# A change to a kernel

A Trainium2 kernel in raw Bass. Each change is traced through the code before it is run; then its result is given, and at the end why.

## The inputs

From the reference program:

~~~python
D_MODEL = 1024
BATCH = 1
SEQ = 2048
DEPTH = 1
D_MIX = D_MODEL
DN_WIDTH = D_MIX // 2
DN_HEADS = 4
DN_HEAD_DIM = DN_WIDTH // DN_HEADS
DN_CONV = 4
DN_CHUNK = 64
CF_WIDTH = D_MIX - DN_WIDTH
CF_KERNEL = 31
IN_COLS = 4 * DN_WIDTH + 2 * DN_HEADS + 2 * CF_WIDTH
N_GROUPS = 8
EXPERTS_PER_GROUP = 8
N_EXPERTS = N_GROUPS * EXPERTS_PER_GROUP
TOP_K = 2
D_EXPERT = D_MODEL // 2
MOE_BLOCK = 128
EPS = 1e-6
N_MOD = 6
kernel_name = "hybrid_deltanet_conformer_hmoe_block"
F32 = jnp.float32
_drawn_inputs = setup_inputs
def setup_inputs(seed: int = 0) -> dict:
    key = jax.random.key(seed)
    ks = jax.random.split(key, 32)
    L, D = DEPTH, D_MODEL
    nrm = lambda k, shape, s: jax.random.normal(k, shape, F32) * s
    gain = lambda k, shape: 1.0 + 0.02 * jax.random.normal(k, shape, F32)
    dt = jnp.exp(jax.random.uniform(ks[7], (L, DN_HEADS), F32) * (math.log(0.1) - math.log(1e-3)) + math.log(1e-3))
    return {
        "x": nrm(ks[0], (BATCH, SEQ, D), 1.0),
        "c": nrm(ks[1], (BATCH, D), 1.0),
        "w_ada": nrm(ks[2], (L, D, N_MOD * D), 0.5 * D ** -0.5),
        "b_ada": nrm(ks[3], (L, N_MOD * D), 0.02),
        "norm_pre_mix": gain(ks[4], (L, D)),
        "norm_post_mix": gain(ks[5], (L, D)),
        "w_in": nrm(ks[6], (L, D, IN_COLS), D ** -0.5),
        "dn_conv_w": nrm(ks[8], (L, DN_CONV, 3 * DN_WIDTH), DN_CONV ** -0.5),
        "dn_a_log": jnp.log(jax.random.uniform(ks[9], (L, DN_HEADS), F32, 1.0, 16.0)),
        "dn_dt_bias": dt + jnp.log(-jnp.expm1(-dt)),
        "dn_norm_w": gain(ks[10], (L, DN_HEAD_DIM)),
        "cf_pw1_b": nrm(ks[11], (L, 2 * CF_WIDTH), 0.02),
        "cf_dw_w": nrm(ks[12], (L, CF_KERNEL, CF_WIDTH), CF_KERNEL ** -0.5),
        "cf_dw_b": nrm(ks[13], (L, CF_WIDTH), 0.02),
        "cf_ln_w": gain(ks[14], (L, CF_WIDTH)),
        "cf_ln_b": nrm(ks[15], (L, CF_WIDTH), 0.02),
        "w_out": nrm(ks[16], (L, D_MIX, D), D_MIX ** -0.5),
        "norm_pre_ffn": gain(ks[17], (L, D)),
        "norm_post_ffn": gain(ks[18], (L, D)),
        "w_router_group": nrm(ks[19], (L, D, N_GROUPS), D ** -0.5),
        "b_router_group": nrm(ks[20], (L, N_GROUPS), 0.01),
        "w_router_expert": nrm(ks[21], (L, D, N_EXPERTS), D ** -0.5),
        "b_router_expert": nrm(ks[22], (L, N_EXPERTS), 0.01),
        "w_gate": nrm(ks[23], (L, N_EXPERTS, D, D_EXPERT), D ** -0.5),
        "w_up": nrm(ks[24], (L, N_EXPERTS, D, D_EXPERT), D ** -0.5),
        "w_down": nrm(ks[25], (L, N_EXPERTS, D_EXPERT, D), D_EXPERT ** -0.5),
    }
def setup_inputs(seed=0):
    import zlib
    import numpy as np
    out = dict(_drawn_inputs(seed))
    spreads = {}
    factors = {'cf_ln_b': 2.693, 'norm_post_ffn': 8.0, 'b_router_expert': 2.887}
    for name, (base, spread) in spreads.items():
        noise = np.random.default_rng([zlib.crc32(name.encode()), seed]).standard_normal(out[name].shape)
        drawn = base * np.exp(spread * noise) if base else spread * noise
        out[name] = __import__('jax').numpy.asarray(drawn.astype(out[name].dtype))
    for name, factor in factors.items():
        out[name] = (out[name] * factor).astype(out[name].dtype)
    return out
~~~

## The kernel

This version passes the check below. Parts that the changes do not touch are left out, as marked.

~~~python
from contextlib import ExitStack
import numpy as np
import concourse.bass as bass
from concourse import mybir
from concourse.alu_op_type import AluOpType as ALU
P = 128
SEQ, D = 2048, 1024
NCH = SEQ // P
KD = D // P
HEADS, HD = 4, 128
DNW = HEADS * HD
CFW = D - DNW
# ... lines 13 to 17 left out
LEVELS = 7
NG, EPG = 8, 8
NE = NG * EPG
NR = NG + NE
DE = 512
KE = DE // P
EPS = 1e-6
# ... lines 25 to 34 stand in the diff
AXX = mybir.AxisListType.X
CH_C, CH_NPRE, CH_NFFN = 0, KD, 2 * KD
CH_DNW = 3 * KD
CH_CFB = CH_DNW + QKVG * DNT
CH_CFW = CH_CFB + 2 * CFG
CH_DWB = CH_CFW + CFG * CFT
CH_LNW, CH_LNB = CH_DWB + CFG, CH_DWB + 2 * CFG
CH_COLS = CH_DWB + 3 * CFG
C_ID, C_UI, C_US, C_LS, C_ONE, C_LV = 0, 1, 2, 3, 4, 5
C_MATS = 5 + LEVELS
R_ADA, R_NPM, R_NPF = 0, 6 * D, 7 * D
R_DNN = 8 * D
# ... lines 47 to 52 left out
def build_setup(nc, ctx, t, dram):
    with ExitStack() as own:
        def sb(name, shape, dt=F32):
            return own.enter_context(nc.sbuf_tensor(name, shape, dt))
        def sem(name):
            return t.ctx.enter_context(nc.semaphore(name))
        mod = sb("mod", [P, 6 * D])
# ... lines 60 to 62 left out
        g2 = sb("g2", [P, D])
        cols = sb("modcols", [P, 4, KD])
        pa = [own.enter_context(nc.psum_tensor(f"ada_ps{s}", [P, 512], F32)) for s in range(2)]
        pt = [own.enter_context(nc.psum_tensor(f"modT_ps{s}", [P, KD, P], F32)) for s in range(2)]
        params_in, rows_in, w_in_loaded = sem("params_in"), sem("rows_in"), sem("w_in_loaded")
        wa_in = [sem("wa_in0"), sem("wa_in1")]
        c_silu, c_spread, ada_ps, ada_added = sem("c_silu"), sem("c_spread"), sem("ada_ps"), sem("ada_added")
        modT_ps, modT_read, tail, decay_exp = sem("modT_ps"), sem("modT_read"), sem("setup_tail"), sem("decay_exp")
        g2_out = sem("g2_out")
        NA = 6 * D // 512
        COLS = (0, 1, 3, 4)
        block = own.enter_context(nc.Block())
        @block.sync
        def _(sp):
            sp.dma_start(t.chp[:], dram["chp"]).then_inc(params_in, 16)
            sp.dma_start(t.cst[:], dram["cst"]).then_inc(params_in, 16)
# ... lines 79 to 87 left out
        def _(act):
# ... lines 89 to 92 left out
            act.dma_start(mod[:], row(R_ADA, 6 * D)).then_inc(rows_in, 16)
            act.dma_start(t.G1[:], row(R_NPM, D)).then_inc(rows_in, 16)
            act.dma_start(g2[:], row(R_NPF, D)).then_inc(rows_in, 16)
# ... lines 96 to 107 left out
        def _(pe):
# ... lines 109 to 117 left out
            for q, m in enumerate(COLS):
                if q >= 2:
                    pe.wait_ge(modT_read, q - 1)
                for k in range(KD):
                    part = mod[:, m * D:(m + 1) * D]
                    part = part[:, k * P:(k + 1) * P] if m < 3 else part.rearrange("p (q k) -> p k q", k=KD)[:, k, :]
                    mm = pe.transpose(pt[q % 2][:, k, :], part, t.cst[:, C_ID, :])
                mm.then_inc(modT_ps, 1)
        @block.vector
        def _(dve):
# ... lines 128 to 135 left out
            dve.scalar_tensor_tensor(t.G1[:], t.G1[:], ROOT_D, mod[:, 2 * D:3 * D], ALU.mult, ALU.mult).then_inc(tail, 1)
            dve.scalar_tensor_tensor(g2[:], g2[:], ROOT_D, mod[:, 5 * D:6 * D], ALU.mult, ALU.mult).then_inc(tail, 1)
# ... lines 138 to 148 left out
            dve.tensor_scalar(t.dnn[:], t.dnn[:], float(HD) ** 0.5, None, ALU.mult)
# ... lines 150 to 152 left out
def build_mixer(nc, t, dram):
    sems = []
    with ExitStack() as own:
        def sb(name, shape, dt=F32):
            return own.enter_context(nc.sbuf_tensor(name, shape, dt))
        def sem(name):
            sems.append(nc.alloc_semaphore(name))
            return sems[-1]
        xin = sb("xin", [P, D])
        junk = sb("junk", [P, D], BF16)
        hT = sb("hT", [P, KD, P])
# ... lines 164 to 171 left out
        h2n = sb("h2n", [P, D])
        sq = cv[:, 0:2 * HEADS, :]
        x1 = sb("x1", [P, D])
# ... lines 175 to 196 left out
        def ps(name, shape):
            return own.enter_context(nc.psum_tensor(name, shape, F32))
        wide = ps("wide_ps", [P, D])
# ... lines 200 to 205 left out
        (x_loaded, x_ss, x_var, x_rstd, xn_ready, xnT_ps, hT_ready) = map(sem, (
            "x_loaded", "x_ss", "x_var", "x_rstd", "xn_ready", "xnT_ps", "hT_ready"))
        (cfa_ps, cfb_ps, q_ps, k_ps, v_ps, z_ps, ba_ps) = map(sem, (
            "cfa_ps", "cfb_ps", "q_ps", "k_ps", "v_ps", "z_ps", "ba_ps"))
        (cfa_evac, cfb_evac, q_evac, k_evac, v_evac, z_evac) = map(sem, (
            "cfa_evac", "cfb_evac", "q_evac", "k_evac", "v_evac", "z_evac"))
        halo_dn, halo_cf, glu_done, cf_tap, dn_tap, z_ready = map(sem, (
            "halo_dn", "halo_cf", "glu_done", "cf_tap", "dn_tap", "z_ready"))
        (ba_biased, ba_neg, ba_exp, ba_ln, beta_den, softplus, g_ready, gU_ready, dec_ps, gates_ps,
         dec_exp, gates_exp, EU_ready, nbe_ready) = map(sem, (
            "ba_biased", "ba_neg", "ba_exp", "ba_ln", "beta_den", "softplus", "g_ready", "gU_ready",
            "dec_ps", "gates_ps", "dec_exp", "gates_exp", "EU_ready", "nbe_ready"))
        (qkv_act, qk_sq, kv_ps, ssq_ps, ssn_ready, rqk_ready, khat_ready, bv_ready, kw_ready, kdec_ready,
         khatT_ps, khatT_ready, kk_ps, attn_ps, KT_ready, attnT_ready) = map(sem, (
# ... lines 220 to 222 left out
        mask_done, p1_ps, p_ready, tp_ps, t_ready, pn_ps, n_ready = map(sem, (
            "mask_done", "p1_ps", "p_ready", "tp_ps", "t_ready", "pn_ps", "n_ready"))
        (wT_ps, nwT_ready, oS_ps, vn_ps, vn_ready, oa_ps, dS_ps, S_decayed, S_ready, o_step, o_ss, o_rs,
         o_gated, oT_ps, oT_ready) = map(sem, (
            "wT_ps", "nwT_ready", "oS_ps", "vn_ps", "vn_ready", "oa_ps", "dS_ps", "S_decayed", "S_ready",
            "o_step", "o_ss", "o_rs", "o_gated", "oT_ps", "oT_ready"))
        (mean_ps, xc_ready, xc_sq, var_ps, lnr_var, lnr_ready, lnd_ready, lnr_ps, cfn_ready, cf_ready) = map(sem, (
            "mean_ps", "xc_ready", "xc_sq", "var_ps", "lnr_var", "lnr_ready", "lnd_ready", "lnr_ps", "cfn_ready",
            "cf_ready"))
        (xr_loaded, mix_ps, mix_ss, mix_var, mix_rstd, mix_normed, x1_ready, x1_ss, x1_var, x1_rstd,
         h2n_ready, x1_out, h2n_out, h2T_ps, h2T_ready, lg_ps, lg_ready, lg_out, pstep, consts_set) = map(sem, (
# ... lines 234 to 236 left out
        ident = t.cst[:, C_ID, :]
# ... lines 238 to 240 left out
        def chunk(ap, i):
            return ap[bass.ds(i, 1)].rearrange("o p d -> (o p) d")
        ITEMS = ((COL_CFA, 1, cfa_ps, v_evac, 0), (COL_CFB, 0, cfb_ps, z_evac, 0),
                 (0, 1, q_ps, cfa_evac, 1), (DNW, 0, k_ps, cfb_evac, 1), (2 * DNW, 1, v_ps, q_evac, 1))
        block = own.enter_context(nc.Block())
        @block.sync
        def _(sp):
# ... lines 248 to 264 left out
            with sp.Fori(0, NCH - 2) as i:
# ... lines 266 to 275 left out
        def _(pe):
# ... lines 277 to 283 left out
            def project(j, first, last):
                for g in range(first, last):
# ... lines 286 to 290 left out
                    for k in range(KD):
                        mm = pe.matmul(pj[bank][:, g % 4, :], t.win[:, k, col + (g % 4) * P:col + (g % 4 + 1) * P],
                                       hT[:, k, :], start=(k == 0), stop=(k == KD - 1))
                    if g % 4 == 3:
                        mm.then_inc(written, 1)
            def project_z(j):
                pe.wait_ge(k_evac, j + 1)
                for k in range(KD):
                    mm = pe.matmul(pj[0][:].rearrange("p a b -> p (a b)"), hT[:, k, :], t.win[:, k, COL_Z:COL_Z + DNW],
# ... lines 300 to 302 left out
                if not isinstance(j, int) or j > 1:
                    pe.wait_ge(lg_ready, j - 1)
                for k in range(KD):
                    mm = pe.matmul(m_ba, hT[:, k, :], t.win[:, k, COL_BA:COL_BA + 2 * HEADS],
                                   start=(k == 0), stop=(k == KD - 1))
                mm.then_inc(ba_ps, 1)
            def decays(j):
                pe.wait_ge(gU_ready, j + 1)
                pe.wait_ge(oT_ready, j)
                pe.matmul(b7[:], t.cst[:, C_LS, :], gU[:], start=True, stop=True).then_inc(dec_ps, 1)
                pe.matmul(m_gate[:, 0:4], t.cst[:, C_UI, :], g4, start=True, stop=True)
                pe.matmul(m_gate[:, 4:8], t.cst[:, C_LS, :], g4, start=True, stop=True)
                pe.matmul(m_gate[:, 8:12], t.cst[:, C_ONE, :], g4, start=True, stop=True).then_inc(gates_ps, 1)
            def keys(i):
# ... lines 317 to 326 left out
                for h in range(2 * HEADS):
                    mm = pe.matmul(m_ssq[:, h:h + 1], sq[:, h, :], t.cst[:, C_ONE, 0:1], start=True, stop=True)
                mm.then_inc(ssq_ps, 1)
            def ln_mean(i):
                pe.wait_ge(cf_tap, CFT * (i + 1))
                pe.wait_ge(ssn_ready, i + 1)
                for g in range(CFG):
                    mm = pe.matmul(m_mean, t.cst[:, C_ONE, :], cvf[:, g, :], start=(g == 0), stop=(g == CFG - 1))
                mm.then_inc(mean_ps, 1)
            def ln_var(i):
                pe.wait_ge(xc_sq, i + 1)
                for g in range(CFG):
                    mm = pe.matmul(m_var, lnsq[:, g, :], t.cst[:, C_ONE, 0:1], start=(g == 0), stop=(g == CFG - 1))
                mm.then_inc(var_ps, 1)
            def ln_spread(i):
                pe.wait_ge(lnd_ready, i + 1)
                pe.matmul(m_lnr, t.cst[:, C_ONE, :], lnd, start=True, stop=True).then_inc(lnr_ps, 1)
# ... lines 344 to 402 left out
            def project_out(i, first, last):
                if first:
# ... lines 405 to 408 left out
                for half in range(2):
                    for k in range(first, last):
                        mm = pe.matmul(wide[:, half * 512:(half + 1) * 512], mixT[:, k, :],
                                       t.wout[:, k, half * 512:(half + 1) * 512], start=(k == HEADS), stop=(k == HEADS - 1))
                if not first:
# ... lines 414 to 426 left out
            def turn(i, before, front, ahead):
# ... lines 428 to 438 left out
                if before:
# ... lines 440 to 443 left out
                for l in range(LEVELS):
# ... lines 445 to 454 left out
                    if before and l == 2:
# ... lines 456 to 459 left out
                if ahead:
# ... lines 461 to 473 left out
            with pe.Fori(1, NCH - 2) as i:
# ... lines 475 to 480 left out
        def _(act):
# ... lines 482 to 485 left out
            def front_hT(j):
                act.wait_ge(xnT_ps, j + 1)
                act.wait_ge(ba_ps, j)
                for k in range(KD):
                    ins = act.activation(hT[:, k, :], pj[1 - k // 4][:, k % 4, :], ACT.Identity, bias=t.B1[:, k:k + 1],
# ... lines 491 to 570 left out
            def turn(i, before, front, ahead):
                j = i + 1
                if before:
# ... lines 574 to 578 left out
                if before:
# ... lines 580 to 585 left out
                if ahead:
# ... lines 587 to 593 left out
                if ahead:
# ... lines 595 to 615 left out
            with act.Fori(1, NCH - 2) as i:
# ... lines 617 to 623 left out
        def _(pool):
            def rsqrt_row(src, mid, dst, after, var, done, j):
                pool.wait_ge(after, j + 1)
                pool.tensor_tensor(mid, src, eps_d, ALU.add).then_inc(var, 1)
                pool.wait_ge(var, j + 1)
                pool.tensor_tensor(dst, mid, hp[:, 0:1], ALU.pow).then_inc(done, 1)
# ... lines 630 to 636 left out
            def front_gU(j):
                pool.wait_ge(g_ready, j + 1)
                pool.wait_ge(p1_ps, LEVELS * j)
                pool.tensor_tensor(gU[:], over_heads(t.cst[:, C_UI, :], HEADS), over_cols(g4, P),
                                   ALU.mult).then_inc(gU_ready, 1)
            def front_EU(j):
                pool.wait_ge(dec_exp, j + 1)
                pool.tensor_tensor(EU[:], EU[:], over_heads(t.cst[:, C_UI, :], HEADS), ALU.mult).then_inc(EU_ready, 1)
# ... lines 645 to 655 left out
            def mask(i, l):
# ... lines 657 to 661 left out
                pool.tensor_tensor(Kl[l % 2][:], KT[:], over_heads(t.cst[:, C_LV + l, :], HEADS),
# ... lines 663 to 686 left out
            pool.memset(eps_d, D * EPS)
# ... lines 688 to 692 left out
            def turn(i, before, front, ahead):
                j = i + 1
                if before:
                    rsqrt_row(ss1, v1, rs1, mix_ss, mix_var, mix_rstd, i - 1)
                keys(i)
                if before:
# ... lines 699 to 706 left out
                if ahead:
# ... lines 708 to 720 left out
            with pool.Fori(1, NCH - 2) as i:
# ... lines 722 to 727 left out
        def _(dve):
# ... lines 729 to 745 left out
            def cf_rounds(j, first, last):
                for r in range(first, last):
# ... lines 748 to 857 left out
            def output(i):
# ... lines 859 to 872 left out
                dve.tensor_reduce(oss, o2[:], AXX, ALU.add).then_inc(o_ss, 1)
            def gate(i):
# ... lines 875 to 895 left out
            o2_ready, o_scaled = sem("o2_ready"), sem("o_scaled")
            def turn(i, before, front, ahead):
# ... lines 898 to 901 left out
                if before:
# ... lines 903 to 907 left out
                if before:
# ... lines 909 to 911 left out
                for l in range(LEVELS):
# ... lines 913 to 924 left out
                    if l == 3 and before:
# ... lines 926 to 928 left out
                if ahead:
# ... lines 930 to 936 left out
                gate(i)
# ... lines 938 to 958 left out
            with dve.Fori(1, NCH - 2) as i:
                turn(i, True, True, True)
            turn(NCH - 2, True, True, False)
            turn(NCH - 1, True, False, False)
            post(NCH - 1)
            h2(NCH - 1)
# ... lines 965 to 980 stand in the diff
            return own.enter_context(nc.sbuf_tensor(name, shape, dt))
        def sem(name):
            return t.ctx.enter_context(nc.semaphore(name))
        lg = sb("lg_all", [P, NCH, NR])
        ids0 = sb("ids0", [P, NCH, 2], I32)
        io8 = sb("io8", [P, 2, NG])
        iop = sb("iop", [P, 1])
        gm, gs, m1, m2, ix, ew, dk = (sb(n, [P, NCH]) for n in ("gm", "gs", "m1", "m2", "ix", "ew", "dk"))
        ge, eq, ohg, sel, oh1, oh2, sel2 = (sb(n, [P, NCH, NG]) for n in ("ge", "eq", "ohg", "sel", "oh1", "oh2", "sel2"))
        M1, M2, MM, CC, V = (sb(n, [P, NCH, NG, EPG]) for n in ("M1", "M2", "MM", "CC", "V"))
        tot, keyrow, cmp_, perm, base_of, diag, base = (
            sb(n, [P, NE]) for n in ("tot", "keyrow", "cmp", "perm", "base_of", "base_diag", "base"))
# ... lines 993 to 999 stand in the diff
        rk = own.enter_context(nc.psum_tensor("rank_ps", [P, NCH * NE], F32))
        ip = own.enter_context(nc.psum_tensor("info_ps", [P, 512], F32))
        cb = own.enter_context(nc.psum_tensor("count_ps", [P, 512], F32))
        cn, ccol, nbr, basr = cb[:, 0:NE], cb[0:NE, NE:NE + 1], cb[:, 2 * NE:3 * NE], cb[:, 3 * NE:4 * NE]
        loaded, step, shifted, gexp, need_e2, e2, m_ready, rank_ps, perm_ready, order_ps, diag_ready, base_ps = map(
            sem, ("route_in", "route_step", "group_shifted", "group_exp", "gap_ready", "gap_exp", "choices_ready",
# ... lines 1006 to 1011 stand in the diff
            sp.dma_start(lg[:], dram["lg"].rearrange("t p e -> p t e")).then_inc(loaded, 16)
            sp.dma_start(ids0[:], dram["ids"]).then_inc(loaded, 16)
            sp.dma_start(io8[:], dram["io8"]).then_inc(loaded, 16)
            sp.dma_start(iop[:], dram["iop"]).then_inc(loaded, 16)
# ... lines 1016 to 1027 stand in the diff
            pool.wait_ge(filled, 16)
            pool.wait_ge(dest_ready, 2)
            for n in range(NCH):
                for k in range(2):
                    pool.indirect_dma_start(
                        out=dram["table"], out_offset=bass.IndirectOffsetOnAxis(ap=dest[:, n, k:k + 1], axis=0),
                        in_=ids0[:, n, k:k + 1].bitcast(U32), in_offset=None).then_inc(scattered, 16)
            pool.wait_ge(scattered, 16 * 2 * NCH)
        @block.scalar
        def _(act):
            act.wait_ge(shifted, 1)
# ... lines 1039 to 1044 stand in the diff
            mmv = MM[:].rearrange("p t g e -> p (t g e)")
            ccv = CC[:].rearrange("p t g e -> p (t g e)")
            pe.matmul(cn, t.cst[:, C_ONE, :], tot[:], start=True, stop=True)
            pe.matmul(ccol, tot[:], t.cst[:, C_ONE, 0:1], start=True, stop=True).then_inc(rank_ps, 1)
            for half in range(2):
                c = slice(half * 512, half * 512 + 512)
                pe.matmul(rk[:, c], t.cst[:, C_US, :], mmv[:, c], start=True, stop=False)
                mm = pe.matmul(rk[:, c], t.cst[:, C_ONE, :], ccv[:, c], start=False, stop=True)
            mm.then_inc(rank_ps, 1)
# ... lines 1054 to 1059 stand in the diff
        def _(dve):
            count = [0]
            def then(ins):
                count[0] += 1
                ins.then_inc(step, 1)
                dve.wait_ge(step, count[0])
            def onehot(values, top, out):
                then(dve.tensor_tensor(eq[:], values, over_cols(top, NG), ALU.is_equal))
                then(dve.scalar_tensor_tensor(eq[:], eq[:], -64.0, over_heads(io8[:, 1, :], NCH), ALU.mult, ALU.add))
                then(dve.tensor_reduce(ix[:], eq[:], AXX, ALU.min))
# ... lines 1070 to 1073 left out
            then(dve.tensor_reduce(gm[:], G, AXX, ALU.max))
# ... lines 1075 to 1078 left out
            then(dve.tensor_reduce(sel[:], V[:].rearrange("p t g e -> p t e g"), AXX, ALU.add))
            then(dve.tensor_reduce(m1[:], sel[:], AXX, ALU.max))
            onehot(sel[:], m1[:], oh1[:])
            then(dve.scalar_tensor_tensor(sel2[:], oh1[:], -1e30, sel[:], ALU.mult, ALU.add))
            then(dve.tensor_reduce(m2[:], sel2[:], AXX, ALU.max))
# ... lines 1084 to 1092 left out
                              ALU.add).then_inc(m_ready, 1)
            dve.wait_ge(rank_ps, 1)
            then(dve.scalar_tensor_tensor(keyrow[:], cn, float(NE), rkc[:, 0:NE], ALU.mult, ALU.add))
            then(dve.scalar_tensor_tensor(keycol[0:NE, :], ccol, float(NE), rkc[0:NE, 2 * NE:], ALU.mult, ALU.add))
            then(dve.tensor_scalar(nbi[0:NE, :], ccol, float(HB - 1), None, ALU.add))
            then(dve.tensor_scalar(nbi[0:NE, :], nbi[0:NE, :], 6, None, ALU.logical_shift_right))
# ... lines 1099 to 1121 stand in the diff
            v3 = V[:].rearrange("p t g e -> p t (g e)")
            then(dve.tensor_tensor(v3, rk[:].rearrange("p (t e) -> p t e", t=NCH), over_heads(base[:], NCH), ALU.add))
            for k, M in enumerate((M1, M2)):
                then(dve.tensor_tensor(M[:], M[:], V[:], ALU.mult))
                then(dve.tensor_reduce(dk[:], M[:].rearrange("p t g e -> p t (g e)"), AXX, ALU.add))
                then(dve.tensor_copy(di[:], dk[:]))
                then(dve.tensor_scalar(rowi[:], di[:], HB - 1, None, ALU.bitwise_and))
                then(dve.tensor_scalar(stepi[:], di[:], SIDE - 1, None, ALU.bitwise_and))
                then(dve.tensor_scalar(stepi[:], stepi[:], 6, None, ALU.logical_shift_right))
                then(dve.tensor_scalar(di[:], di[:], 13, None, ALU.logical_shift_right))
                then(dve.scalar_tensor_tensor(rowi[:], di[:], float(HB), rowi[:], ALU.mult, ALU.add))
                dve.scalar_tensor_tensor(dest[:, :, k], rowi[:], float(STEPS + 2), stepi[:], ALU.mult,
                                         ALU.add).then_inc(dest_ready, 1)
                dve.wait_ge(dest_ready, k + 1)
            dve.wait_ge(gexp, 1)
            then(dve.tensor_reduce(gs[:], ge[:], AXX, ALU.add))
            dve.wait_ge(e2, 1)
# ... lines 1139 to 1145 stand in the diff
            dve.wait_ge(ready, 1)
def build_experts(nc, r, t, dram):
    with ExitStack() as own:
        def sb(name, shape, dt=F32):
# ... lines 1150 to 1156 stand in the diff
        gcol, scol = sb("gather_rows", [P, 1], U32), sb("scatter_rows", [P, 1], U32)
        gate, up = (own.enter_context(nc.psum_tensor(n, [P, DE], F32)) for n in ("gate_ps", "up_ps"))
        xp = [own.enter_context(nc.psum_tensor(f"xT{n}_ps", [P, 4, P], F32)) for n in range(2)]
        hp = own.enter_context(nc.psum_tensor("hidT_ps", [P, KE, P], F32))
        yp = [own.enter_context(nc.psum_tensor(f"y{n}_ps", [P, 512], F32)) for n in range(2)]
        (cleared, gcol_set, scol_set, x_in, y_out, xT_ps, xT_ready, gate_done, up_done, silu_done, hid_ready,
         hidT_done, hidT_ready, y0_done, y1_done, y0_ready, y1_ready) = map(sem, (
            "xg_cleared", "gather_rows_set", "scatter_rows_set", "x_in", "y_out", "xT_done", "xT_ready", "gate_done",
            "up_done", "silu_done", "hid_ready", "hidT_done", "hidT_ready", "y0_done", "y1_done", "y0_ready",
            "y1_ready"))
# ... lines 1167 to 1210 stand in the diff
            def gather(s):
                pool.wait_ge(x_in, 16 * s)
                pool.wait_ge(xT_ps, 2 * s)
                pool.tensor_copy(gcol[:], r.tok[:, bass.ds(s, 1)]).then_inc(gcol_set, 1)
                pool.wait_ge(gcol_set, s + 1)
                pool.wait_ge(cleared, 1)
                pool.indirect_dma_start(out=xg[:], out_offset=None, in_=dram["h2"],
                                        in_offset=bass.IndirectOffsetOnAxis(ap=gcol[:], axis=0),
                                        bounds_check=s + (SEQ - 1), oob_is_err=False).then_inc(x_in, 16)
            def scatter(s):
                pool.wait_ge(y_out, 16 * s)
                pool.tensor_copy(scol[:], r.ids[:, bass.ds(s, 1)]).then_inc(scol_set, 1)
# ... lines 1223 to 1226 left out
                pool.indirect_dma_start(out=dram["y"], out_offset=bass.IndirectOffsetOnAxis(ap=scol[:], axis=0),
                                        in_=y[:], in_offset=None,
                                        bounds_check=s + (2 * SEQ - 1), oob_is_err=False).then_inc(y_out, 16)
# ... lines 1230 to 1232 left out
            with pool.Fori(0, steps) as s:
# ... lines 1234 to 1238 left out
        def _(pe):
            def x_transposes(s, half):
                if half == 0:
# ... lines 1242 to 1244 left out
                for k in range(4 * half, 4 * half + 4):
                    mm = pe.transpose(xp[half][:, k % 4, :], xv[:, k, :], ident)
                mm.then_inc(xT_ps, 1)
            def gate_up(s, u, m):
                out, before, done = ((gate, silu_done, gate_done), (up, hid_ready, up_done))[m]
                if m == 0:
# ... lines 1251 to 1258 stand in the diff
                pe.wait_ge(hid_ready, s + 1)
                pe.wait_ge(hidT_ready, s)
                hv = hs[:].rearrange("p (q k) -> p k q", k=KE)
                for k in range(KE):
                    mm = pe.transpose(hp[:, k, :], hv[:, k, :], ident)
                mm.then_inc(hidT_done, 1)
            def down(s, u, half):
# ... lines 1266 to 1293 stand in the diff
        def _(act):
            steps = steps_of(act)
            def x_evac(s):
                act.wait_ge(xT_ps, 2 * (s + 1))
                act.wait_ge(up_done, s)
                for k in range(KD):
                    ins = act.activation(xT[:, k, :], xp[k // 4][:, k % 4, :], ACT.Identity,
                                         bias=t.B2[:, k:k + 1], scale=t.A2[:, k:k + 1])
                ins.then_inc(xT_ready, 1)
            def silu(s):
                act.wait_ge(gate_done, s + 1)
                act.wait_ge(hidT_done, s)
                act.activation(hs[:], gate[:], ACT.Silu).then_inc(silu_done, 1)
            def hid_evac(s):
                act.wait_ge(hidT_done, s + 1)
                act.wait_ge(y1_done, s)
                act.copy(hT[:], hp[:]).then_inc(hidT_ready, 1)
            x_evac(0)
            with act.Fori(0, steps) as s:
# ... lines 1313 to 1316 left out
        def _(dve):
            steps = steps_of(dve)
            with dve.Fori(0, steps) as s:
                dve.wait_ge(up_done, s + 1)
                dve.wait_ge(silu_done, s + 1)
                dve.tensor_tensor(hs[:], hs[:], up[:], ALU.mult).then_inc(hid_ready, 1)
                for half in range(2):
                    dve.wait_ge(y_done[half], s + 1)
                    dve.wait_ge(y_out, 16 * s)
                    dve.tensor_copy(y[:, half * 512:(half + 1) * 512], yp[half][:]).then_inc(y_ready[half], 1)
def build_combine(nc, r, t, dram):
    with ExitStack() as own:
        TILES = 4
        def sb(name, shape, dt=F32):
            return own.enter_context(nc.sbuf_tensor(name, shape, dt))
        def sem(name):
            return t.ctx.enter_context(nc.semaphore(name))
        def four(make, name, *a):
            return [make(f"{name}{u}", *a) for u in range(TILES)]
        G2 = sb("G2", [P, D])
        yy, xx, oo = four(sb, "yy", [P, 2, D]), four(sb, "xx", [P, D]), four(sb, "oo", [P, D])
        junk = four(sb, "junk2_", [P, D], BF16)
        ss, var, rs = four(sb, "css", [P, 1]), four(sb, "cvar", [P, 1]), four(sb, "crs", [P, 1])
        hp = sb("half_pow2", [P, 2])
        g2_in, hp_set = sem("g2_in"), sem("half_pow_set")
        y_in, x_in, first, moe, ss_done, var_done, rs_done, scaled, added, stored = (four(sem, n) for n in (
# ... lines 1343 to 1347 left out
        block = own.enter_context(nc.Block())
        @block.sync
        def _(sp):
            sp.dma_start(G2[:], dram["g2"].to_broadcast([P, D])).then_inc(g2_in, 16)
            with sp.Fori(0, TURNS) as i:
                for u in range(TILES):
                    sp.wait_ge(moe[u], i)
                    sp.dma_start(yy[u][:], yd[bass.ds(TILES * i + u, 1)].rearrange("o p k d -> (o p) k d")).then_inc(y_in[u], 16)
                    sp.wait_ge(added[u], i)
                    sp.dma_start(xx[u][:], x1d[bass.ds(TILES * i + u, 1)].rearrange("o p d -> (o p) d")).then_inc(x_in[u], 16)
        @block.scalar
        def _(act):
            with act.Fori(0, TURNS) as i:
# ... lines 1361 to 1363 left out
                for u in range(TILES):
                    act.wait_ge(added[u], i + 1)
                    act.dma_start(od[bass.ds(TILES * i + u, 1)].rearrange("o p d -> (o p) d"), oo[u][:]).then_inc(stored[u], 16)
# ... lines 1367 to 1369 left out
        def _(pool):
            pool.memset(hp[:, 0:1], -0.5)
            pool.memset(hp[:, 1:2], D * EPS).then_inc(hp_set, 1)
            pool.wait_ge(hp_set, 1)
            with pool.Fori(0, TURNS) as i:
# ... lines 1375 to 1380 left out
        def _(dve):
            dve.wait_ge(g2_in, 16)
            with dve.Fori(0, TURNS) as i:
                for u in range(TILES):
                    w = r.wts[:, bass.ds(TILES * i + u, 1), :].rearrange("p o k -> p (o k)")
                    dve.wait_ge(y_in[u], 16 * (i + 1))
                    dve.wait_ge(stored[u], 16 * i)
                    dve.tensor_scalar(oo[u][:], yy[u][:, 0, :], w[:, 0:1], None, ALU.mult).then_inc(first[u], 1)
                    dve.wait_ge(first[u], i + 1)
# ... lines 1390 to 1399 left out
def build(nc, dram):
    with ExitStack() as ctx:
        def sb(where, name, shape, dt=F32):
            return where.enter_context(nc.sbuf_tensor(name, shape, dt))
        t, r = Tiles(), Tiles()
        t.ctx = ctx
        t.cst = sb(ctx, "cst", [P, C_MATS, P])
        t.A2, t.B2 = sb(ctx, "A2", [P, KD]), sb(ctx, "B2", [P, KD])
        with ExitStack() as mix:
            t.A1, t.B1 = sb(mix, "A1", [P, KD]), sb(mix, "B1", [P, KD])
            t.chp = sb(mix, "chp", [P, CH_COLS])
            t.G1 = sb(mix, "G1", [P, D])
            t.dnn = sb(mix, "dnn", [P, HD])
            t.gaterow, t.babias = sb(mix, "gaterow", [P, 2 * HEADS]), sb(mix, "babias", [P, 2 * HEADS])
            t.nega, t.halfb = sb(mix, "nega", [P, HEADS]), sb(mix, "halfb", [P, 2 * CFG])
            t.rbias = sb(mix, "rbias", [P, NR])
            t.wr = sb(mix, "wr", [P, KD, NR])
            t.win, t.wout = sb(mix, "win", [P, KD, IN_COLS]), sb(mix, "wout", [P, KD, D])
# ... lines 1418 to 1429 stand in the diff
def _constants():
    p, c = np.arange(P)[:, None], np.arange(P)[None, :]
    mats = [p == c, c >= p, c > p, c < p, np.ones((P, P))]
    mats += [(((p ^ c) >> n) == 1) & (c > p) for n in range(LEVELS)]
    cst = np.stack(mats, axis=1).astype(np.float32)
    pair = np.stack([np.arange(PAIRS // 2), PAIRS - 1 - np.arange(PAIRS // 2)], axis=1).reshape(-1)
    rank_at = (2 * pair[:, None] + np.arange(2)[None, :]).reshape(-1)
    rkc = np.concatenate([np.broadcast_to(NE - 1 - np.arange(NE), (P, NE)), np.broadcast_to(rank_at, (P, NE)),
                          NE - 1 - np.arange(P)[:, None]], axis=1).astype(np.float32)
    io8 = np.broadcast_to(np.stack([np.arange(8), np.arange(8) + 64]), (P, 2, 8)).astype(np.float32)
    iop = np.arange(P, dtype=np.float32)[:, None]
    tok = np.arange(NCH)[None, :] * P + np.arange(P)[:, None]
    ids = np.stack([2 * tok, 2 * tok + 1], axis=2).astype(np.int32)
    return {"cst": cst, "io8": io8, "iop": iop, "ids": ids, "rkc": rkc}
def kernel(**inputs):
# ... lines 1445 to 1459 left out
    feeds = {"x": a["x"][0], "chp": chp, "rows": rows, "w_ada": a["w_ada"][0], "w_in": cols(a["w_in"][0]),
             "w_out": cols(a["w_out"][0]), "w_r": w_r, "w_gate": a["w_gate"][0], "w_up": a["w_up"][0],
             "w_down": a["w_down"][0]}
    feeds.update(_constants())
    nc = _bacc.Bacc("TRN2", target_bir_lowering=False, num_devices=1, dynamic_dma_scratch_size=2048)
    arrays, dram = {}, {}
    for n, v in feeds.items():
        v = np.ascontiguousarray(v)
        arrays[f"in_{n}_dram"] = v
        dram[n] = nc.dram_tensor(f"in_{n}_dram", v.shape, mybir.dt.from_np(v.dtype), kind="ExternalInput").ap()
    for n, shape, dt in (("x1", (SEQ, D), F32), ("h2", (SEQ, D), F32), ("y", (2 * SEQ, D), F32),
                         ("lg", (NCH, P, NR), F32), ("g2", (1, D), F32), ("table", (P * (STEPS + 2), 1), U32)):
        dram[n] = nc.dram_tensor(f"{n}_dram", shape, dt, kind=SCRATCH).ap()
    dram["out"] = nc.dram_tensor("out_0_dram", (1, SEQ, D), F32, kind="ExternalOutput").ap()
# ... lines 1474 to 1476 left out
~~~

## The check

Each version is built for the chip and then run in the instruction-level simulator with its race detector on. The run must end, and the outputs must be finite and agree with the reference within bounds. A version can fail by a data race, a semaphore race, a deadlock, NaN or inf, wrong values, a read of memory that it has not written, or a refusal by the build. The simulator fills memory that was never written with NaN and refuses most reads of bytes that still belong to an earlier tile.

## Change 1, to the kernel above

~~~diff
--- before.py
+++ after.py
@@ -25,10 +25,12 @@
 ROOT_D = float(D) ** 0.5
 HB = P // 2
 PAIRS = NE // 2
+LONG = 20
 STEPS = 2 * SEQ // HB + PAIRS
+I_START, I_SHORT = LONG, 2 * LONG + 1
+I_COLS = I_SHORT + STEPS + 1
 SIDE = 1 << 13
 FREE_ROW = 1 << 14
-SLOTS = 4
 SCRATCH = "Internal"
 F32, BF16, I32, U32 = mybir.dt.float32, mybir.dt.bfloat16, mybir.dt.int32, mybir.dt.uint32
 ACT = mybir.ActivationFunctionType
@@ -965,16 +967,20 @@
             logits(NCH - 1)
     nc.clear_and_free_semaphores(sems)
     nc.all_engine_barrier()
-def load_gate_up(sp, r, dram, experts, u, landed):
-    for m, (w, done) in enumerate((("w_gate", r.gate_in), ("w_up", r.up_in))):
-        for side in range(2):
-            if m:
-                sp.wait_ge(r.gate_in[u][side], landed)
-            sp.dma_start(r.wgu[:, 2 * u + side, m * KD:(m + 1) * KD, :].rearrange("p k f -> p (k f)"),
-                         dram[w][bass.ds(experts[side], 1)].rearrange("o (p k) f -> p (o k f)", p=P)).then_inc(
-                             done[u][side], 16)
-def experts_of(sp, r, i, u):
-    return [sp.value_load(r.info[0:1, bass.ds(4 * i + 2 * u + side, 1)], min_val=0, max_val=NE - 1) for side in range(2)]
+MATS = ("w_gate", "w_up", "w_down")
+def weights_of(dram, m, expert):
+    w = dram[MATS[m]][bass.ds(expert, 1)]
+    return w.rearrange("o (p k) f -> p (o k f)", p=P)
+def load_long(sp, r, dram, m, expert, u):
+    dst = r.longdn[:, u] if m == 2 else r.longgu[:, u, m * KD:(m + 1) * KD, :]
+    sp.dma_start(dst.rearrange("p k f -> p (k f)"), weights_of(dram, m, expert)).then_inc(r.long_in[m][u], 16)
+def load_short(sp, r, dram, m, expert):
+    dst = r.shortdn[:] if m == 2 else r.shortgu[:, m * KD:(m + 1) * KD, :]
+    sp.dma_start(dst.rearrange("p k f -> p (k f)"), weights_of(dram, m, expert)).then_inc(r.short_in[m], 16)
+def long_expert(sp, r, a):
+    return sp.value_load(r.info[0:1, bass.ds(a, 1)], min_val=0, max_val=NE - 1)
+def short_expert(sp, r, s):
+    return sp.value_load(r.info[0:1, bass.ds(s + I_SHORT, 1)], min_val=0, max_val=NE - 1)
 def build_routing(nc, r, t, dram):
     with ExitStack() as own:
         def sb(name, shape, dt=F32):
@@ -993,7 +999,11 @@
         rkc = sb("rank_consts", [P, 2 * NE + 1])
         keycol, rankcol, nbcol, basecol = (sb(n, [P, 1]) for n in ("keycol", "rankcol", "nbcol", "basecol"))
         nbi = sb("nbi", [P, 1], I32)
-        starts = sb("starts", [P, PAIRS + 1])
+        rank_at, srow = sb("rank_at", [P, NE]), sb("step_row", [P, STEPS + 1])
+        nbs = sb("blocks_at", [P, NE])
+        starts, starts1 = sb("starts", [P, LONG + 1]), sb("starts1", [P, NE - LONG + 1])
+        vcol, vend = sb("first_step", [P, 1]), sb("end_step", [P, 1])
+        after, inside = sb("after_first", [P, STEPS + 1]), sb("inside", [P, STEPS + 1])
         di, rowi, stepi = (sb(n, [P, NCH], I32) for n in ("di", "rowi", "stepi"))
         dest = sb("dest", [P, NCH, 2], U32)
         fill = sb("fill", [P, STEPS + 2], U32)
@@ -1006,6 +1016,7 @@
                   "rank_ps", "perm_ready", "order_ps", "diag_ready", "base_ps"))
         filled, dest_ready, scattered, table_in = map(sem, ("filled", "dest_ready", "scattered", "table_in"))
         fill_set, info_ready, ready = sem("fill_set"), sem("info_ready"), sem("route_ready")
+        inside_ready, short_ps = sem("inside_ready"), sem("short_ps")
         block = own.enter_context(nc.Block())
         @block.sync
         def _(sp):
@@ -1016,12 +1027,13 @@
             sp.dma_start(rkc[:], dram["rkc"]).then_inc(loaded, 16)
             sp.wait_ge(fill_set, 1)
             sp.dma_start(dram["table"].rearrange("(p b) o -> p (b o)", p=P), fill[:]).then_inc(filled, 16)
-            sp.wait_ge(info_ready, 2)
-            for u in range(2):
-                load_gate_up(sp, r, dram, experts_of(sp, r, 0, u), u, 16)
-            sp.wait_ge(scattered, 16 * 2 * NCH)
-            sp.dma_start(r.ids[:], dram["table"].rearrange("(p b) o -> p (b o)", p=P)).then_inc(table_in, 16)
-            sp.wait_ge(table_in, 16)
+            sp.wait_ge(info_ready, 3)
+            first, second, short = long_expert(sp, r, 0), long_expert(sp, r, 1), short_expert(sp, r, 0)
+            for m in range(3):
+                load_long(sp, r, dram, m, first, 0)
+                load_short(sp, r, dram, m, short)
+            for m in range(3):
+                load_long(sp, r, dram, m, second, 1)
         @block.gpsimd
         def _(pool):
             pool.memset(fill[:], FREE_ROW).then_inc(fill_set, 1)
@@ -1039,6 +1051,9 @@
             act.activation(ge[:], ge[:], ACT.Exp).then_inc(gexp, 1)
             act.wait_ge(need_e2, 1)
             act.activation(ew[:], ew[:], ACT.Exp).then_inc(e2, 1)
+            act.wait_ge(scattered, 16 * 2 * NCH)
+            act.dma_start(r.ids[:], dram["table"].rearrange("(p b) o -> p (b o)", p=P)).then_inc(table_in, 16)
+            act.wait_ge(table_in, 16)
         @block.tensor
         def _(pe):
             pe.wait_ge(m_ready, 1)
@@ -1054,6 +1069,8 @@
             pe.wait_ge(perm_ready, 1)
             pe.matmul(nbr, nbcol[0:NE, :].to_broadcast([NE, P]), perm[0:NE, :], start=True, stop=True)
             pe.matmul(ip[0:1, 0:NE], iop[0:NE, :], perm[0:NE, :], start=True, stop=True).then_inc(order_ps, 1)
+            pe.wait_ge(inside_ready, 1)
+            pe.matmul(ip[0:1, NE:NE + STEPS + 1], iop[0:NE, :], inside[0:NE, :], start=True, stop=True).then_inc(short_ps, 1)
             pe.wait_ge(diag_ready, 1)
             pe.matmul(basr, t.cst[0:NE, C_ONE, :], diag[0:NE, :], start=True, stop=True).then_inc(base_ps, 1)
         @block.vector
@@ -1099,23 +1116,40 @@
             then(dve.tensor_copy(nbcol[0:NE, :], nbi[0:NE, :]))
             then(dve.tensor_scalar(cmp_[0:NE, :], keyrow[0:NE, :], keycol[0:NE, :], None, ALU.is_gt))
             then(dve.tensor_reduce(rankcol[0:NE, :], cmp_[0:NE, :], AXX, ALU.add))
+            ra = rank_at[:, 0:LONG].rearrange("p (i t) -> p i t", t=2)
+            H = LONG // 2
+            then(dve.tensor_scalar(rank_at[:, LONG:], rkc[:, LONG:NE], -1.0, float(NE - 1), ALU.mult, ALU.add))
+            then(dve.tensor_scalar(ra[:, :, 0], rkc[:, 0:H], -1.0, float(NE - 1), ALU.mult, ALU.add))
+            then(dve.tensor_scalar(ra[:, :, 1], rkc[:, 0:H], float(LONG - NE), None, ALU.add))
             then(dve.memset(starts[:, 0:1], 0.0))
-            dve.tensor_scalar(perm[0:NE, :], rkc[0:NE, NE:2 * NE], rankcol[0:NE, :], None,
+            then(dve.memset(starts1[:, 0:1], 0.0))
+            then(dve.memset(srow[:, 0:1], 0.0))
+            then(dve.tensor_tensor_scan(srow[:, 1:], t.cst[:, C_ONE, 0:STEPS], t.cst[:, C_ONE, 0:STEPS], 0.0, ALU.mult, ALU.add))
+            dve.tensor_scalar(perm[0:NE, :], rank_at[0:NE, :], rankcol[0:NE, :], None,
                               ALU.is_equal).then_inc(perm_ready, 1)
             dve.wait_ge(order_ps, 1)
             dve.wait_ge(perm_ready, 1)
-            then(dve.tensor_tensor_scan(starts[:, 1:], t.cst[:, C_ONE, 0:PAIRS], nbr.rearrange("p (r s) -> p s r", s=2)[:, 0, :],
-                                        0.0, ALU.mult, ALU.add))
-            dve.tensor_copy(r.info[0:1, 0:NE], ip[0:1, 0:NE]).then_inc(info_ready, 1)
-            dve.tensor_copy(r.info[0:1, NE:], starts[0:1, :]).then_inc(info_ready, 1)
-            bo = base_of[0:NE, :].rearrange("p (r s) -> p r s", s=2)
-            for side in range(2):
-                then(dve.tensor_scalar(bo[:, :, side], starts[0:NE, 0:PAIRS], float(HB), float(side * SIDE), ALU.mult,
-                                       ALU.add))
-            then(dve.tensor_tensor(base_of[0:NE, :], base_of[0:NE, :], perm[0:NE, :], ALU.mult))
-            then(dve.tensor_reduce(basecol[0:NE, :], base_of[0:NE, :], AXX, ALU.add))
+            then(dve.tensor_scalar(nbs[:, 0:LONG], nbr[:, 0:LONG], 1.0, None, ALU.max))
+            then(dve.tensor_copy(nbs[:, LONG:], nbr[:, LONG:]))
+            then(dve.tensor_tensor_scan(starts[:, 1:], t.cst[:, C_ONE, 0:LONG], nbs[:, 0:LONG], 0.0, ALU.mult, ALU.add))
+            then(dve.tensor_tensor_scan(starts1[:, 1:], t.cst[:, C_ONE, 0:NE - LONG], nbs[:, LONG:], 0.0, ALU.mult, ALU.add))
+            bo = base_of[0:NE, :]
+            then(dve.tensor_scalar(bo[:, 0:LONG], starts[0:NE, 0:LONG], float(HB), None, ALU.mult))
+            then(dve.tensor_scalar(bo[:, LONG:], starts1[0:NE, 0:NE - LONG], float(HB), float(SIDE), ALU.mult, ALU.add))
+            then(dve.tensor_tensor(bo, bo, perm[0:NE, :], ALU.mult))
+            then(dve.tensor_reduce(basecol[0:NE, :], bo, AXX, ALU.add))
+            then(dve.tensor_scalar(vcol[0:NE, :], basecol[0:NE, :], 1.0 / HB, float(-SIDE // HB), ALU.mult, ALU.add))
+            then(dve.tensor_tensor(vend[0:NE, :], vcol[0:NE, :], nbcol[0:NE, :], ALU.add))
+            then(dve.tensor_scalar(after[0:NE, :], srow[0:NE, :], vcol[0:NE, :], None, ALU.is_ge))
+            dve.scalar_tensor_tensor(inside[0:NE, :], srow[0:NE, :], vend[0:NE, :], after[0:NE, :], ALU.is_lt,
+                                     ALU.mult).then_inc(inside_ready, 1)
+            dve.tensor_copy(r.info[0:1, 0:LONG], ip[0:1, 0:LONG]).then_inc(info_ready, 1)
+            then(dve.tensor_tensor(starts[:, LONG:], starts[:, LONG:], starts1[:, NE - LONG:], ALU.max))
+            dve.tensor_copy(r.info[0:1, I_START:I_SHORT], starts[0:1, :]).then_inc(info_ready, 1)
             dve.tensor_scalar(diag[0:NE, :], t.cst[0:NE, C_ID, 0:NE], basecol[0:NE, :], None,
                               ALU.mult).then_inc(diag_ready, 1)
+            dve.wait_ge(short_ps, 1)
+            dve.tensor_copy(r.info[0:1, I_SHORT:], ip[0:1, NE:NE + STEPS + 1]).then_inc(info_ready, 1)
             dve.wait_ge(base_ps, 1)
             then(dve.tensor_copy(base[:], basr))
             dve.wait_ge(rank_ps, 2)
@@ -1139,7 +1173,7 @@
             then(dve.scalar_tensor_tensor(gs[:], ew[:], 1.0, gs[:], ALU.add, ALU.mult))
             then(dve.reciprocal(r.wts[:, :, 0], gs[:]))
             then(dve.tensor_tensor(r.wts[:, :, 1], r.wts[:, :, 0], ew[:], ALU.mult))
-            dve.wait_ge(info_ready, 2)
+            dve.wait_ge(info_ready, 3)
             dve.wait_ge(table_in, 16)
             dve.tensor_scalar(r.tok[:].bitcast(I32), r.ids[:].bitcast(I32), 1, None,
                               ALU.logical_shift_right).then_inc(ready, 1)
@@ -1150,7 +1184,6 @@
             return own.enter_context(nc.sbuf_tensor(name, shape, dt))
         def sem(name):
             return t.ctx.enter_context(nc.semaphore(name))
-        wdn = sb("wdn", [P, SLOTS, KE, D])
         xg, xT = sb("xg", [P, D]), sb("xT", [P, KD, P])
         hs, hT = sb("hid", [P, DE]), sb("hidT", [P, KE, P])
         y = sb("y", [P, D])
@@ -1167,44 +1200,40 @@
         y_done, y_ready = (y0_done, y1_done), (y0_ready, y1_ready)
         ident = t.cst[:, C_ID, :]
         sides = (slice(0, HB), slice(HB, P))
-        def start_of(eng, pair):
-            return eng.value_load(r.info[0:1, bass.ds(pair + NE, 1)], min_val=0, max_val=STEPS)
+        def start_of(eng, a):
+            return eng.value_load(r.info[0:1, bass.ds(a + I_START, 1)], min_val=0, max_val=STEPS)
         def steps_of(eng):
-            return eng.value_load(r.info[0:1, NE + PAIRS:NE + PAIRS + 1], min_val=2 * SEQ // P, max_val=STEPS)
+            return eng.value_load(r.info[0:1, I_START + LONG:I_START + LONG + 1], min_val=LONG, max_val=STEPS)
         block = own.enter_context(nc.Block())
         @block.sync
         def _(sp):
-            def load(i, u):
-                experts = experts_of(sp, r, i, u)
-                first = isinstance(i, int)
-                landed = 16
-                if not first:
-                    end = start_of(sp, 2 * i + u - 1)
-                    sp.reg_mul(counts[0], i, 16)
-                    sp.reg_add(counts[1], counts[0], 16)
-                    before, landed = (sp.snap(x) for x in counts)
-                    for side in range(2):
-                        sp.wait_ge(r.dn_in[1 - u][side], landed if u else before)
-                        sp.wait_ge(r.gate_in[u][side], before)
-                        sp.wait_ge(r.up_in[u][side], before)
-                    sp.wait_ge(up_done, end)
-                    load_gate_up(sp, r, dram, experts, u, landed)
-                    sp.wait_ge(y1_done, end)
-                for side in range(2):
-                    sp.wait_ge(r.up_in[u][side], landed)
-                    sp.dma_start(wdn[:, 2 * u + side].rearrange("p k d -> p (k d)"),
-                                 dram["w_down"][bass.ds(experts[side], 1)].rearrange(
-                                     "o (p k) d -> p (o k d)", p=P)).then_inc(r.dn_in[u][side], 16)
-            counts = [sp.alloc_register(n) for n in ("landed_before", "landed")]
-            load(0, 0)
-            load(0, 1)
-            with sp.Fori(1, PAIRS // 2) as i:
-                load(i, 0)
-                load(i, 1)
+            freed = (gate_done, up_done, y1_done)
+            def steps_but_last(first, end):
+                with sp.Fori(first, end - 1) as s:
+                    short = short_expert(sp, r, s + 1)
+                    for m in range(3):
+                        sp.wait_ge(freed[m], s + 1)
+                        load_short(sp, r, dram, m, short)
+            def expert_steps(i, u, ahead, follows):
+                first, end = start_of(sp, 2 * i + u), start_of(sp, 2 * i + u + 1)
+                steps_but_last(first, end)
+                if follows:
+                    short = short_expert(sp, r, end)
+                    if ahead:
+                        long = long_expert(sp, r, 2 * i + u + 2)
+                    for m in range(3):
+                        sp.wait_ge(freed[m], end)
+                        load_short(sp, r, dram, m, short)
+                        if ahead:
+                            load_long(sp, r, dram, m, long, u)
+            with sp.Fori(0, LONG // 2 - 1) as i:
+                expert_steps(i, 0, True, True)
+                expert_steps(i, 1, True, True)
+            expert_steps(LONG // 2 - 1, 0, False, True)
+            expert_steps(LONG // 2 - 1, 1, False, False)
             for u in range(2):
-                for side in range(2):
-                    for weights_in in (r.gate_in, r.up_in, r.dn_in):
-                        sp.wait_ge(weights_in[u][side], 16 * (PAIRS // 2))
+                for m in range(3):
+                    sp.wait_ge(r.long_in[m][u], 16 * (LONG // 2))
         @block.gpsimd
         def _(pool):
             steps = steps_of(pool)
@@ -1251,8 +1280,8 @@
                     pe.wait_ge(xT_ready, s + 1)
                 pe.wait_ge(before, s)
                 for k in range(KD):
-                    for side in range(2):
-                        mm = pe.matmul(out[sides[side], :], xT[:, k, sides[side]], r.wgu[:, 2 * u + side, m * KD + k, :],
+                    for side, w in enumerate((r.longgu[:, u], r.shortgu[:])):
+                        mm = pe.matmul(out[sides[side], :], xT[:, k, sides[side]], w[:, m * KD + k, :],
                                        start=(k == 0), stop=(k == KD - 1))
                 mm.then_inc(done, 1)
             def hid_transposes(s):
@@ -1266,28 +1295,27 @@
                 pe.wait_ge(hidT_ready, s + 1)
                 pe.wait_ge(y_ready[half], s)
                 for k in range(KE):
-                    for side in range(2):
-                        mm = pe.matmul(yp[half][sides[side], :], hT[:, k, sides[side]],
-                                       wdn[:, 2 * u + side, k, half * 512:(half + 1) * 512],
+                    for side, w in enumerate((r.longdn[:, u], r.shortdn[:])):
+                        mm = pe.matmul(yp[half][sides[side], :], hT[:, k, sides[side]], w[:, k, half * 512:(half + 1) * 512],
                                        start=(k == 0), stop=(k == KE - 1))
                 mm.then_inc(y_done[half], 1)
             x_transposes(0, 0)
             x_transposes(0, 1)
-            with pe.Fori(0, PAIRS // 2) as i:
+            def landed(m, i, u, s):
+                pe.wait_ge(r.long_in[m][u], 16 * (i + 1))
+                pe.wait_ge(r.short_in[m], 16 * (s + 1))
+            with pe.Fori(0, LONG // 2) as i:
                 for u in range(2):
                     first, end = start_of(pe, 2 * i + u), start_of(pe, 2 * i + u + 1)
                     with pe.Fori(first, end) as s:
-                        pe.wait_ge(r.gate_in[u][0], 16 * (i + 1))
-                        pe.wait_ge(r.gate_in[u][1], 16 * (i + 1))
+                        landed(0, i, u, s)
                         gate_up(s, u, 0)
-                        pe.wait_ge(r.up_in[u][0], 16 * (i + 1))
-                        pe.wait_ge(r.up_in[u][1], 16 * (i + 1))
+                        landed(1, i, u, s)
                         gate_up(s, u, 1)
                         x_transposes(s + 1, 0)
                         hid_transposes(s)
                         x_transposes(s + 1, 1)
-                        pe.wait_ge(r.dn_in[u][0], 16 * (i + 1))
-                        pe.wait_ge(r.dn_in[u][1], 16 * (i + 1))
+                        landed(2, i, u, s)
                         down(s, u, 0)
                         down(s, u, 1)
         @block.scalar
@@ -1418,12 +1446,12 @@
             build_setup(nc, mix, t, dram)
             build_mixer(nc, t, dram)
         r.ids, r.tok = sb(ctx, "ids", [P, STEPS + 2], U32), sb(ctx, "tok", [P, STEPS + 2], U32)
-        r.info = sb(ctx, "info", [1, NE + PAIRS + 1], I32)
+        r.info = sb(ctx, "info", [1, I_COLS], I32)
         r.wts = sb(ctx, "wts", [P, NCH, 2])
-        r.wgu = sb(ctx, "wgu", [P, SLOTS, 2 * KD, DE])
-        r.gate_in, r.up_in, r.dn_in = (
-            [[ctx.enter_context(nc.semaphore(f"{n}{u}{side}")) for side in range(2)] for u in range(2)]
-            for n in ("gate_in", "up_in", "down_in"))
+        r.longgu, r.longdn = sb(ctx, "longgu", [P, 2, 2 * KD, DE]), sb(ctx, "longdn", [P, 2, KE, D])
+        r.shortgu, r.shortdn = sb(ctx, "shortgu", [P, 2 * KD, DE]), sb(ctx, "shortdn", [P, KE, D])
+        r.long_in = [[ctx.enter_context(nc.semaphore(f"long_{n}{u}")) for u in range(2)] for n in ("gate", "up", "down")]
+        r.short_in = [ctx.enter_context(nc.semaphore(f"short_{n}")) for n in ("gate", "up", "down")]
         build_routing(nc, r, t, dram)
         build_experts(nc, r, t, dram)
         build_combine(nc, r, t, dram)
~~~

### Trace

1. Hunks in order.
- Constants: LONG=20, I_START=20, I_SHORT=41, STEPS=96, I_COLS=138.
- Loaders: per-expert `load_long` and `load_short`, with semaphores `long_in[m][u]` and `short_in[m]`.
- Routing tiles: rank_at, srow, nbs, starts, starts1, vcol, vend, after, inside.
- Semaphores `inside_ready` and `short_ps`.
- SP waits `info_ready` 3 and loads two long experts and one short. The table read moves to ACT.
- PE adds a matmul into `ip[0:1, NE:NE+STEPS+1]`.
- DVE: new placement arithmetic and three info copies.
- Experts: wdn goes, SP is rewritten, and PE takes side 0 from long tiles and side 1 from short tiles.
- build: new `info`, weight tiles and semaphores.

2. Is `rank_at` a permutation? `rkc[:, 0:NE]` holds 63-e. Columns 20..63 give -(63-e)+63 = e. Even column 2i gives i. Odd column 2i+1 gives 63-i+20-64 = 19-i. For i=0: 0, 19. For i=5: 5, 14. For i=9: 9, 10. All of 0..63 appear once, so `perm` has a single one in each row and column.

3. Step counts. `nbs[:, 0:LONG]` is at least 1, so `starts` grows by at least 1 per long expert. The long total is at most 64+20 = 84. The short 44 experts hold the smallest counts, at most 2816 assignments, so at most 44+44 = 88 steps. The maximum stays below 96. The lower bound `min_val=LONG` holds because starts[20] is at least 20. Column LONG is raised to the maximum of both totals after `bo` has read only columns 0..19, and `then` waits.

4. Does the short-expert row come out right? `float(-SIDE // HB)` is -128. A short expert has basecol = 64*v+8192, hence vcol=v. A long one has vcol of starts-128, and vend stays at or below -44, so `inside` is 0 for every srow from 0 to 96. The scan gives srow 1..96 after the zero. `iop.T @ inside` gives the expert at each step, or 0 where none is active. That is a valid expert, and its rows are FREE_ROW in the table. Destinations decode as side = dk>>13 and step = (dk & 8191)>>6, consistent with the base.

5. DVE dependencies. The memsets, scans, vcol, vend and after each go through `then`, which waits for completion. `inside` is not read by DVE. `diag` reads a completed basecol. `nbcol` was completed by `then` before vend. The scan inputs from `t.cst` have 96, 20 or 44 columns, all inside 128. All SBUF operands start at partition 0.

6. PSUM on the new PE path. PE runs `pe.wait_ge(inside_ready, 1)` and then writes `ip[0:1, NE:NE+STEPS+1]`, columns 64..160. `ip` is `[P, 512]` F32, exactly one 2 KiB bank. start=True clears written bits but not data, so columns 0..63 keep the order row. The values survive.

7. What does DVE do at that moment? The producer ends in `.then_inc(inside_ready, 1)`. The very next DVE instruction is `dve.tensor_copy(r.info[0:1, 0:LONG], ip[0:1, 0:LONG])`, a read of the same bank in partition 0. Is there an edge between that read and the matmul? PE has waited in this block for `m_ready`, `perm_ready` and `inside_ready` only, and all three are raised before the copy. The copy increments `info_ready`, on which PE never waits. In the other direction, DVE waits for `short_ps` only three instructions later. `order_ps` orders the copy after the earlier matmuls only. Nothing orders the pair.

8. Do disjoint columns excuse it? The Trainium skill's "PSUM — Partial Sum Buffer" page says that a TensorE write and a VectorE read in one bank and 32-partition quadrant collide even at different columns, and that guarding must be by bank and quadrant. Both accesses are in quadrant 0, bank of `ip`. The copy starts as `inside` finishes, just when PE is released, so overlap is likely as well as permitted.

9. Is the other shared bank, `cb`, guarded? The reads of `nbr` both go through `then`. `basr` is written after `diag_ready`, which follows them, and is read after `base_ps`. While DVE reads `ip` after `short_ps`, PE may write `basr`, but that is a different bank. Only `ip` is exposed.

10. info extents: order 0..19, starts 20..40, short 41..137. `short_expert(end)` reaches at most 96+41 = 137. The long look-ahead is at most 2*8+1+2 = 19. `info_ready` reaches 3 from DVE alone, and SP and DVE wait for 3. The third copy needs `short_ps`, which PE gives without needing SP, so no cycle exists.

11. Table path. ACT waits `scattered` 512 and then reads the table; `table_in` 16 releases DVE. ACT first does the `gexp`/`e2` work: `need_e2` comes from DVE before its `table_in` wait. Part of that code is left out, but the moved wait sits after `e2`, so DVE's `e2` wait is met.

12. Expert loads, first trips. Suppose starts 0, 3, 5. Routing issues short step 0. `steps_but_last(0,3)` runs s=0,1 and loads shorts 1 and 2 after freed 1 and 2. Then end=3 loads short 3 and long 2 after freed 3. For expert 1, s=3 loads short 4, and end=5 loads short 5 and long 3. The last expert loads nothing at its end. Each u gets 10 long loads, matching 16*10.

13. Can weight semaphores be met by another load? `short_in[m]` for s+1 is issued after `freed[m]` >= s+1. That increment comes from PE matmuls issued after waiting 16*(s+1). In this example one load per semaphore is in flight. `long_in` is likewise held by `freed[m]` >= end. Down is freed by `y1_done`, after both halves. The loads therefore overwrite nothing still read.

14. Space: weights are 65536+32768+32768+16384 = 147456 bytes, against 196608 before in the expert phase. Routing adds 16384 over the old wgu and about 2 KiB of tiles. With roughly 34 KiB of routing tiles and 6 KiB of constants the total is near 190 KiB, below the roughly 208 KiB that is usable.

15. Weighing. Placement, loads, counts and space close. The finding is the unordered same-bank pair on `ip`, in routing, before any output is made. It is open on every schedule as an ordering fault. The remaining doubt is whether the detector judges by bank or only by bytes. The forecast is a data race reported as a PSUM bank conflict between the `info` copy and the short-expert matmul.

Verdict before the run: it fails with a data race (chance of passing: 32 in 100).

### Result

The version was refused by the build.

~~~text
AssertionError: ran out of SBUF while allocating tensor junk2_1 (dt.bfloat16[128, 1024]); need 2048B, have 288B (base=229056, top=229344)
  line 1457, in build: build_combine(nc, r, t, dram)
  line 1366, in build_combine: junk = four(sb, "junk2_", [P, D], BF16)
  line 1363, in four: return [make(f"{name}{u}", *a) for u in range(TILES)]
  line 1359, in sb: return own.enter_context(nc.sbuf_tensor(name, shape, dt))
~~~

## Trying a fix

The message says that junk2_1 needs 2048 bytes and 288 remain, with base=229056 and top=229344. The weight tiles are entered on ctx, so they stay allocated through build_combine: longgu 65536, longdn 32768, shortgu 32768 and shortdn 16384, together 147456 bytes. Before, wgu kept 131072 there, while wdn belonged to build_experts and was gone. Change 1 therefore adds 16384 to the combine phase, whose G2, yy, xx and oo take 69632 and whose four junk tiles take 8192. With 6144 for cst, only one junk tile fits. Trace step 14 totals routing and experts, not combine. A repair has to free over 6 KiB. Combine reads no weights, so a stack covering only routing and experts frees all 147456 and shrinks no tile.

~~~diff
--- before.py
+++ after.py
@@ -1449,10 +1449,11 @@
         r.info = sb(ctx, "info", [1, I_COLS], I32)
         r.wts = sb(ctx, "wts", [P, NCH, 2])
-        r.longgu, r.longdn = sb(ctx, "longgu", [P, 2, 2 * KD, DE]), sb(ctx, "longdn", [P, 2, KE, D])
-        r.shortgu, r.shortdn = sb(ctx, "shortgu", [P, 2 * KD, DE]), sb(ctx, "shortdn", [P, KE, D])
         r.long_in = [[ctx.enter_context(nc.semaphore(f"long_{n}{u}")) for u in range(2)] for n in ("gate", "up", "down")]
         r.short_in = [ctx.enter_context(nc.semaphore(f"short_{n}")) for n in ("gate", "up", "down")]
-        build_routing(nc, r, t, dram)
-        build_experts(nc, r, t, dram)
+        with ExitStack() as weights:
+            r.longgu, r.longdn = sb(weights, "longgu", [P, 2, 2 * KD, DE]), sb(weights, "longdn", [P, 2, KE, D])
+            r.shortgu, r.shortdn = sb(weights, "shortgu", [P, 2 * KD, DE]), sb(weights, "shortdn", [P, KE, D])
+            build_routing(nc, r, t, dram)
+            build_experts(nc, r, t, dram)
         build_combine(nc, r, t, dram)
 def _constants():
~~~

The stack closes after build_experts, so the combine tiles, about 78 KiB, start where longgu stood, and the space closes. The new risk is reuse of weight bytes: SP waits for every long load, PE for every short one, and the earlier version already reused wdn bytes across the same block boundary. The larger doubt is the pair of trace step 7 on ip, which the refusal hid and this patch leaves; the detector may report it. Chance of passing: 57 in 100.

The patched version failed with a data race.

~~~text
PsumBankConflict: PSUM bank conflict (core 0): PE WRITE(info_ps) and the earlier DVE READ(info_ps) both use PSUM bank 2, partitions 0-31, and nothing orders them: the earlier instruction is DVE instruction #3664 and engine PE is only synchronized with DVE instructions through #3663. Two engines may not access one 2048-byte PSUM bank within the same 32-partition quadrant at the same time, reads included and whether or not their bytes overlap (here partitions 0-0 on DVE and 0-0 on PE): the bank is one single-ported RAM per partition and the hardware does not arbitrate. On trn2 the NEFF runs to completion and NRT reports TRAINIUM_NC_ERROR_TYPE_PSUM_COLLISION (NRT_EXEC_COMPLETED_WITH_ERR, code 1004), a colliding read can return corrupted data and a colliding Activation or DVE write is mostly dropped; measured for every pairing of a PE write, an Activation read or write and a DVE read or write in one block, clean across quadrants and across banks. Order the two with a semaphore wait, or put them on different banks. (neuron-cc's scheduler fences such pairs, in a pass concourse does not run
~~~

### A second try, on top of the first

The first cause was right and its patch held: junk2_1 is allocated, and the fault the refusal hid now shows, the one in steps 7 and 8 of the trace. The message names a PE write to info_ps after an unordered DVE read in bank 2, partitions 0-31. PE knows DVE through #3663, likely the producer of inside_ready, while #3664 is likely the next instruction, the copy of ip[0:1, 0:LONG]. PE waits for inside_ready alone before its matmul into columns from NE. A repair can hold that matmul until the copy completes. The copy already raises info_ready first, and DVE adds the second increment after it, so PE can wait for 1. The cb reads finish before diag_ready releases basr.

~~~diff
--- before.py
+++ after.py
@@ -1071,4 +1071,5 @@
             pe.matmul(ip[0:1, 0:NE], iop[0:NE, :], perm[0:NE, :], start=True, stop=True).then_inc(order_ps, 1)
             pe.wait_ge(inside_ready, 1)
+            pe.wait_ge(info_ready, 1)
             pe.matmul(ip[0:1, NE:NE + STEPS + 1], iop[0:NE, :], inside[0:NE, :], start=True, stop=True).then_inc(short_ps, 1)
             pe.wait_ge(diag_ready, 1)
~~~

The wait puts the order copy before the short matmul, and short_ps already puts that matmul before the third copy. No cycle forms, because the first info copy needs only order_ps and earlier DVE work. The later info_ready increments follow the counted one in DVE order, so the semaphore is sound. The expert loops and the reuse of weight memory by combine have likely not run yet, and a fault there is the remaining risk. Chance of passing: 80 in 100.

The patched version passed the check.

The run confirms both patches together, not on a chip; the first was not run to its end alone. They cure both faults and give up only the short-expert matmul's overlap with the order copy. A separate bank for its output would also do. One figure is wrong: "about 78 KiB" is 77880 bytes, about 76 KiB.

## Why change 1 failed

A tensor holds its bytes until its stack exits, and the live total must stay under the top; the code and the message give this rule. Before, `wdn` left with `build_experts`.

The second rule is the PSUM page's: guard by bank and quadrant, not by column. Earlier `ip` took one matmul, which `order_ps` put ahead of its only read, so no later PE write could meet that read.

On a chip. The build refuses this version, so no program exists and nothing reaches a chip.

The trace in hindsight. Step 14 went wrong. It stopped at "near 190 KiB", taking routing as the peak, and never summed `build_combine`, where tensors in `ctx` are still live. The printed shapes give at least 155128 bytes in `ctx` plus 77880 in combine, 233008 in all, far above the 208 KiB (212992 bytes) that the step used as its limit. That limit was itself not the one of this build: the old layout, whose combine phase ends at about 218700, built and passed. Step 15 carried the error on when it said that space closes.

Steps 7 and 8 were right about a second fault, and step 15 was right that it is open on every schedule. Its doubt, whether the detector judges by bank or only by bytes, is settled by the second run: by bank and quadrant. The patched version closes the pair with `pe.wait_ge(info_ready, 1)`, since the first `info_ready` increment is on the order copy. The refusal comes before any simulation, so ranking the race first in step 15 was wrong for this version.

To carry over. When a change moves buffers from a phase's own stack to one that outlives it, or enlarges buffers there, sum the SBUF of every later phase against the limit, not only of the phases that use those buffers.
